# A change to a kernel

A Trainium2 kernel in Tile for eight cores. Each change is traced through the code before it is run; then its result is given, and at the end why.

## The inputs

From the reference program:

~~~python
D_MODEL = 1024
BATCH = 1
SEQ = 256
DEPTH = 2
CHUNK = 64
D_MIX = D_MODEL
N_SUB = 3
EPS = 1e-6
D_FF = ((8 * D_MODEL // 3 + 127) // 128) * 128
M_HEADS = 4
M_DQK = D_MODEL // 16
M_DV = D_MODEL // 8
M_WIDTH = M_HEADS * M_DV
GATE_CAP = 15.0
CONV_WIDTH = D_MODEL // 4
CONV_K = 3
A_HEADS = 4
A_KV_HEADS = 2
A_GROUP = A_HEADS // A_KV_HEADS
A_DH = D_MODEL // 16
A_WIDTH = A_HEADS * A_DH
WINDOW = 128
WIN_CHUNKS = WINDOW // CHUNK
N_BUCKETS = 32
MAX_DISTANCE = 128
SPLIT_SIZES = (M_HEADS * M_DQK, M_HEADS * M_DQK, M_WIDTH, M_HEADS, M_HEADS, M_WIDTH,
               CONV_WIDTH, CONV_WIDTH, CONV_WIDTH,
               A_HEADS * A_DH, A_KV_HEADS * A_DH, A_KV_HEADS * A_DH)
P_IN = sum(SPLIT_SIZES)
kernel_name = 'hybrid_mlstm_conv_swa_block'
_drawn_inputs = setup_float32
def setup_float32(seed: int = 0) -> dict:
    key = jax.random.key(0)
    ks = jax.random.split(key, 18)
    f32 = jnp.float32
    D = D_MODEL
    def nrm(k, shape, scale):
        return jax.random.normal(k, shape, f32) * scale
    return {
        'x': nrm(ks[0], (BATCH, SEQ, D), 1.0),
        'c': nrm(ks[1], (BATCH, D), 1.0),
        'ada_w': nrm(ks[2], (DEPTH, D, N_SUB * 3 * D), 0.5 * D ** -0.5),
        'ada_b': nrm(ks[3], (DEPTH, N_SUB * 3 * D), 0.01),
        'norm_pre': 1.0 + nrm(ks[4], (DEPTH, N_SUB, D), 0.05),
        'norm_post': 1.0 + nrm(ks[5], (DEPTH, N_SUB, D), 0.05),
        'ffn_w_gate': nrm(ks[6], (DEPTH, 2, D, D_FF), D ** -0.5),
        'ffn_w_up': nrm(ks[7], (DEPTH, 2, D, D_FF), D ** -0.5),
        'ffn_w_down': nrm(ks[8], (DEPTH, 2, D_FF, D), D_FF ** -0.5),
        'w_in': nrm(ks[9], (DEPTH, D, P_IN), D ** -0.5),
        'mlstm_igate_bias': nrm(ks[10], (DEPTH, M_HEADS), 0.1),
        'mlstm_fgate_bias': jnp.linspace(3.0, 6.0, M_HEADS, dtype=f32)[None, :]
                            + nrm(ks[11], (DEPTH, M_HEADS), 0.1),
        'mlstm_head_norm': 1.0 + nrm(ks[12], (DEPTH, M_WIDTH), 0.05),
        'conv_w': nrm(ks[13], (DEPTH, CONV_K, CONV_WIDTH), CONV_K ** -0.5),
        'attn_sinks': nrm(ks[14], (DEPTH, A_HEADS), 0.5),
        'rel_bias_table': nrm(ks[15], (N_BUCKETS, A_HEADS), 0.5),
        'w_out': nrm(ks[16], (DEPTH, D_MIX, D), D_MIX ** -0.5),
    }
def setup_float32(seed=0):
    import zlib
    import numpy as np
    out = dict(_drawn_inputs(seed))
    spreads = {}
    factors = {'mlstm_igate_bias': 64.0, 'attn_sinks': 8.0}
    for name, (base, spread) in spreads.items():
        noise = np.random.default_rng([zlib.crc32(name.encode()), seed]).standard_normal(out[name].shape)
        drawn = base * np.exp(spread * noise) if base else spread * noise
        out[name] = jnp.asarray(drawn.astype(out[name].dtype))
    for name, factor in factors.items():
        out[name] = (out[name] * factor).astype(out[name].dtype)
    return out
def setup_inputs():
    return {k: jnp.asarray(v).astype(jnp.bfloat16) for k, v in setup_float32(0).items()}
~~~

## The kernel

This version passes the check below. Parts that the changes do not touch are left out, as marked.

~~~python
import ml_dtypes
import numpy as np
import concourse.bass as bass
from concourse import mybir
BF = mybir.dt.bfloat16
F32 = mybir.dt.float32
I32 = mybir.dt.int32
A = mybir.AluOpType
AF = mybir.ActivationFunctionType
AX = mybir.AxisListType
RG = [list(range(8))]
EPS = 1e-6
NB = 2
T = 128
DFF = 2816
FS = DFF // 8
# ... lines 17 to 31 left out
def _consts():
    ident = np.eye(128, dtype=np.float32)
# ... lines 34 to 37 left out
    kc, qc = j // 64 - 2, i // 64
# ... lines 39 to 42 left out
def kernel(tc, ins, outs):
    nc = tc.nc
    V, S, PE, SP, G = nc.vector, nc.scalar, nc.tensor, nc.sync, nc.gpsimd
# ... lines 46 to 49 left out
    with ExitStack() as es:
        cst = es.enter_context(tc.sbuf_pool(name="cst", bufs=1))
        wk = es.enter_context(tc.sbuf_pool(name="wk", bufs=2))
# ... lines 53 to 56 left out
        def bank(tag, bufs, dt=F32):
            return psp.tile([128, 512 if dt == F32 else 1024], dt, name="ps_" + tag, tag=tag, bufs=bufs)
        def pa():
            return bank("A", 3)
        def pb():
            return bank("B", 2)
# ... lines 63 to 66 left out
        ident, trim, am = kcst[:, 0:128], kcst[:, 128:256], kcst[:, 256:512]
        ohb = cst.tile([32, 384], BF, name="ohb")
        ones = cst.tile([128, 128], BF, name="ones")
        o1024 = cst.tile([128, 128], BF, name="o1024")
        o128 = cst.tile([128, 128], BF, name="o128")
        onesf = cst.tile([128, 128], F32, name="onesf")
        kc = cst.tile([128, 2], F32, name="kc")
# ... lines 74 to 94 left out
        vr2 = cst.tile([72, 128], BF, name="vr2")
# ... lines 96 to 102 left out
        for s in range(4):
            wg.append(cst.tile([128, 8, FS], BF, name=f"wg{s}"))
            wu.append(cst.tile([128, 8, FS], BF, name=f"wu{s}"))
            wd.append(cst.tile([128, 3, 1024], BF, name=f"wd{s}"))
# ... lines 107 to 116 left out
        wo = [cst.tile([128, 1024], BF, name=f"wo{l}") for l in range(2)]
# ... lines 118 to 146 left out
        S.dma_start(out=kcst[:], in_=nc.inline_tensor(k_cst, name="k_cst")[:, :])
# ... lines 148 to 150 left out
        S.dma_start(out=vr1[0:72], in_=ins["ada_b"][0].rearrange("(k p) -> k p", p=128))
        S.dma_start(out=vr0[0:48], in_=ins["norm_pre"].rearrange("l s (k p) -> (l s k) p", p=128))
        S.dma_start(out=vr0[48:96], in_=ins["norm_post"].rearrange("l s (k p) -> (l s k) p", p=128))
        gs_b = cst.tile([128, 3, 8], BF, name="gs_b")
        gb = cst.tile([128, 2, 2], F32, name="gb")
        sk = cst.tile([128, 2, 2], F32, name="sk")
        nsk = cst.tile([128, 2, 2], F32, name="nsk")
# ... lines 158 to 171 left out
        def loads2():
            load_ada(0, 2)
            bias_back()
            load_ffn(1)
        def loads3():
            SP.dma_start(out=vr2[:], in_=ins["ada_b"][1].rearrange("(k p) -> k p", p=128))
            load_ada(1, 0)
            load_ffn(2)
            load_ada(1, 1)
            load_win(1)
            load_ada(1, 2)
            load_ffn(3)
# ... lines 184 to 187 left out
        def sigmoid(o, x, scale=-1.0):
# ... lines 189 to 192 left out
        pt = bank("T", 1, BF)
# ... lines 194 to 200 left out
        vc3 = cst.tile([128, 8], F32, name="vc3")
        vc2 = cst.tile([128, 72], F32, name="vc2")
        def vtrans(vc, vr, n):
            p = bank("T", 1, BF)
            PE.transpose(p[:, 0:n], vr[0:n], ident[0:n, 0:n])
            V.tensor_copy(vc[:, 0:n], p[:, 0:n])
# ... lines 207 to 209 left out
        def exchange(*xs_):
            outs_ = [x[0] for x in xs_]
            with tc.collective(replica_groups=RG, shared_outs=outs_, sems=len(xs_)) as cc:
                incs = []
                for (dst, src, kind), r in zip(xs_, cc.sems):
                    pat = {"repeat": "R p f -> S p R f"} if kind == "ag" else {"rearrange": "R p S f -> S p R f"}
                    incs.append(cc.remote_dma_broadcast_einops(dst, src, remote_sem=r, **pat))
                for (dst, src, kind), r, inc in zip(xs_, cc.sems, incs):
                    cc.wait_inc(r, inc, acquire=[dst])
        msg = {}
        def mods_mm(s):
            l, i = divmod(s, 3)
            pm = bank("T", 1)
            for q in range(3):
                for k in range(8):
                    PE.matmul(pm[:, q:q + 1], lhsT=adw[l][:, i, k, q * 128:q * 128 + 128], rhs=cT[:, k:k + 1], start=k == 0, stop=k == 7)
            ms = wk.tile([128, 3], F32, name="ms")
            V.tensor_copy(ms[:], pm[:, 0:3])
            mg = wk.tile([128, 8, 3], F32, name="mg")
            msg[s] = mg
            return (mg[:], ms[:], "ag")
        def mods_post(s):
            l, i = divmod(s, 3)
            vb = (vc1, vc2)[l]
            mm = wk.tile([128, 8, 3], F32, name="mm")
            V.tensor_tensor(mm[:], msg[s][:], vb[:, 24 * i:24 * i + 24].rearrange("p (r f) -> p r f", f=3), op=A.add)
            m = mm[:].rearrange("p r f -> p (r f)")
            V.scalar_tensor_tensor(av[:, s], m[:, 8:16], 1.0, vc0[:, 8 * s:8 * s + 8], op0=A.add, op1=A.mult)
            V.tensor_copy(bv[:, s], m[:, 0:8])
            V.scalar_tensor_tensor(cv[:, s], m[:, 16:24], 1.0, vc0[:, 48 + 8 * s:56 + 8 * s], op0=A.add, op1=A.mult)
# ... lines 240 to 259 left out
        def t816(nm, dt=F32):
            return wk.tile([128, 8, 16], dt, name=nm)
        def new_h(b):
            hsh[b] = wk.tile([128, 8, 16], BF, name=f"hsh{b}")
        def apply_h(b, s, xa, r):
            u = t816("hu")
            V.tensor_tensor(u[:], xa[:], tk(r[:]), op=A.mult)
            V.tensor_tensor(hsh[b][:], u[:], bk(bv[:, s]), op=A.add)
        ysrc = [None] * NB
        class Steps:
            def __init__(self, d):
                self.d = d
            def __call__(self, *names):
                for n in names:
                    if n in self.d:
                        self.d[n]()
        ALL = "total sq1 cy st1 ln1 ex1 tt x sq2 xa st2 ln2 ex2 u h".split()
        def P2(b, s, yr):
            st = {}
            def total():
                py = bank("Y", 2)
                for r in range(8):
                    PE.matmul(py[:, 0:128], lhsT=ident, rhs=yr[:, r], start=r == 0, stop=r == 7)
                st["py"] = py[:, 0:128].rearrange("p (k t) -> p k t", k=8)
                st["ps"] = bank("Y", 2)
            def stat():
                st["p"] = stats(st["sq"], st["ps"])
            def ln(nm):
                st["r"] = wk.tile([128, 16], F32, name="rs" + nm)
                S.activation(st["r"][:], st["p"][:, 0:16], AF.Ln, bias=kc[:, 0:1])
            def ex():
                S.activation(st["r"][:], st["r"][:], AF.Exp, scale=-0.5)
            def xa():
                st["xa"] = t816("xa")
                V.tensor_tensor(st["xa"][:], xT[b][:], bk(av[:, s + 1]), op=A.mult)
            def sqa():
                st["sq"] = sqr(st["py"], "a")
            def cy():
                st["cy"] = t816("cy")
                V.tensor_tensor(st["cy"][:], st["py"], bk(cv[:, s]), op=A.mult)
            def sqb():
                st["sq"] = sqr(xT[b][:], "b")
            def hu():
                st["u"] = t816("hu")
                V.tensor_tensor(st["u"][:], st["xa"][:], tk(st["r"][:]), op=A.mult)
            def hb():
                V.tensor_tensor(hsh[b][:], st["u"][:], bk(bv[:, s + 1]), op=A.add)
            def tt():
                st["tt"] = t816("tt")
                V.tensor_tensor(st["tt"][:], st["cy"][:], tk(st["r"][:]), op=A.mult)
            def xadd():
                V.tensor_tensor(xT[b][:], xT[b][:], st["tt"][:], op=A.add)
            d = dict(total=total, sq1=sqa, cy=cy, st1=stat, ln1=lambda: ln("a"), ex1=ex, tt=tt, x=xadd)
            if s < 5:
                d.update(sq2=sqb, xa=xa, st2=stat, ln2=lambda: ln("b"), ex2=ex, u=hu, h=hb)
            return Steps(d)
        def warm(n):
            p = bank("T", 1)
            for _ in range(n):
                PE.matmul(p[:, 0:512], lhsT=ident, rhs=kcst[:], start=True, stop=True)
        def down(b, wt, rhs):
            ys = wk.tile([128, 8, 8, 16], BF, name=f"ys{b}", bufs=1)
            ps = [pb(), pb()]
            for hb in range(2):
                for jj in range(4):
                    fb = hb * 4 + jj
                    PE.matmul(ps[hb][:, jj * 128:jj * 128 + 128], lhsT=wt(fb), rhs=rhs, start=True, stop=True)
                evac(ys, ps, hb)
            ysrc[b] = ys[:].rearrange("p s j i -> p s (j i)")
        def hblk(hT, k):
            return hT[:, :, k * 16:k * 16 + 16]
        def ffn1(b, s, f, hT, z):
            act = wk.tile([128, 3, 128], BF, name="act")
            g01, gu2, u01 = pa(), pa(), pa()
            def mm(o_, w, j):
                o, n = FBLK[j]
                for k in range(8):
                    PE.matmul(o_[0:n], lhsT=w[:, k, o:o + n], rhs=hblk(hT, k), start=k == 0, stop=k == 7)
            gc = wk.tile([128, 384], F32, name="gc")
            sg = wk.tile([128, 384], F32, name="sg")
            c01, c2 = (slice(0, 128), slice(0, 256)), (slice(0, 96), slice(256, 384))
            actf = act[:].rearrange("p j t -> p (j t)")
            def sig(c, i):
                if i == 0:
                    S.activation(sg[c], gc[c], AF.Exp, scale=-1.0)
                elif i == 1:
                    S.activation(sg[c], sg[c], AF.Ln, bias=1.0)
                else:
                    S.activation(sg[c], sg[c], AF.Exp, scale=-1.0)
            mm(g01[:, 0:128], wg[f], 0)
            mm(g01[:, 128:256], wg[f], 1)
            V.tensor_scalar(gc[c01], g01[c01], -80.0, None, op0=A.max)
            z("total", "sq1", "cy")
            mm(gu2[:, 0:128], wg[f], 2)
            sig(c01, 0)
            V.tensor_scalar(gc[c2], gu2[0:96, 0:128], -80.0, None, op0=A.max)
            sig(c01, 1)
            z("st1", "ln1")
            mm(u01[:, 0:128], wu[f], 0)
            sig(c01, 2)
            z("ex1")
            sig(c2, 0)
            V.tensor_tensor(gc[c01], gc[c01], sg[c01], op=A.mult)
            mm(u01[:, 128:256], wu[f], 1)
            sig(c2, 1)
            z("tt")
            sig(c2, 2)
            mm(gu2[:, 128:256], wu[f], 2)
            V.tensor_tensor(actf[c01], gc[c01], u01[c01], op=A.mult)
            z("x", "sq2")
            V.tensor_tensor(gc[c2], gc[c2], sg[c2], op=A.mult)
            z("xa")
            V.tensor_tensor(actf[c2], gc[c2], gu2[0:96, 128:256], op=A.mult)
            ys = wk.tile([128, 8, 8, 16], BF, name=f"ys{b}", bufs=1)
            ps = [pb(), pb()]
            def dn(hb, k):
                n = FBLK[k][1]
                for jj in range(4):
                    fb = hb * 4 + jj
                    PE.matmul(ps[hb][:, jj * 128:jj * 128 + 128], lhsT=wd[f][0:n, k, fb * 128:fb * 128 + 128], rhs=act[0:n, k], start=k == 0 and jj == 0, stop=k == 2, skip_group_check=True)
            dn(0, 0)
            dn(0, 1)
            z("st2", "ln2", "ex2", "u", "h")
            dn(1, 0)
            dn(0, 2)
            evac(ys, ps, 0)
            dn(1, 1)
            dn(1, 2)
            evac(ys, ps, 1)
            ysrc[b] = ys[:].rearrange("p s j i -> p s (j i)")
        def evac(ys, ps, hb):
            for eng, j0, j1 in (((S, 0, 4),), ((V, 0, 2), (S, 2, 4)))[hb]:
                dst = ys[:, :, hb * 4 + j0:hb * 4 + j1, :].rearrange("p s j i -> p j s i")
                src = ps[hb][:, j0 * 128:j1 * 128].rearrange("p (j s i) -> p j s i", j=j1 - j0, s=8)
                (S.copy if eng is S else V.tensor_copy)(dst, src)
        wrep = [cst.tile([128, 2, 8, 128], BF, name=f"wrep{l}") for l in range(2)]
        kT = [cst.tile([64, 256], BF, name=f"kT{l}") for l in range(2)]
        vv = [cst.tile([128, 2, 128], BF, name=f"vv{l}") for l in range(2)]
        Gc = [cst.tile([128, 256], F32, name=f"Gc{l}") for l in range(2)]
        Mx = [cst.tile([128, 256], F32, name=f"Mx{l}") for l in range(2)]
        acol = [cst.tile([128, 2], F32, name=f"acol{l}") for l in range(2)]
        uc = [cst.tile([128, 258], F32, name=f"uc{l}") for l in range(2)]
        akT = [cst.tile([128, 256], BF, name=f"akT{l}") for l in range(2)]
        vz = [cst.tile([128, 2, 192], BF, name=f"vz{l}") for l in range(2)]
        bias = cst.tile([128, 2, 256], F32, name="bias")
        for l in range(2):
            G.memset(uc[l][:, 0:2], 0.0)
            G.memset(vz[l][:], 0.0)
        bbs = []
        def bias_out():
            tb2 = cst.tile([32, 2], BF, name="tb2")
            V.tensor_copy(tb2[:], tb_[:, bass.ds(g2 * 2, 2)])
            for h in range(2):
                p = bank("T", 1)
                PE.matmul(p[:, 0:384], lhsT=tb2[:, h:h + 1].to_broadcast([32, 128]), rhs=ohb[:], start=True, stop=True)
                rb = wk.tile([128, 384], BF, name="rb")
                V.tensor_copy(rb[:], p[:, 0:384])
                SP.dma_start(out=drp[h], in_=rb[:])
        def bias_back():
            for h in range(2):
                bb = wk.tile([128, 256], BF, name="bb")
                SP.dma_start(out=bb[:], in_=bass.AP(drp, h * 128 * 384 + 127, [[383, 128], [1, 256]]))
                bbs.append(bb)
        def mixer_setup():
            for l in range(2):
                V.tensor_copy(gb[:, l, 0:1], gs_b[:, 0, bass.ds(h4 + 4 * l, 1)])
                V.tensor_copy(gb[:, l, 1:2], gs_b[:, 1, bass.ds(h4 + 4 * l, 1)])
                V.tensor_copy(sk[:, l], gs_b[:, 2, bass.ds(g2 * 2 + 4 * l, 2)])
            V.tensor_scalar(nsk[:], sk[:], -1.0, None, op0=A.mult)
            vtrans(vc3, vr3, 8)
        def make_wrep(l):
            for q in range(2):
                G.tensor_copy(wrep[l][:, q], w8[l][:, :, bass.ds(h4 + 4 * q, 1)].to_broadcast([128, 8, 128]))
# ... lines 433 to 611 stand in the diff
        for k in range(8):
            PE.transpose(px[:, k * 32:k * 32 + 32], xs[:, k * 128:k * 128 + 128], ident[0:32, 0:32])
        for b in range(NB):
            V.tensor_copy(xT[b][:], px[:, 0:256].rearrange("p (k b t) -> p k b t", k=8, b=2)[:, :, b])
        vtrans(vc1, vr1, 72)
        vtrans(vc0, vr0, 96)
        for q in (48, 64, 72, 88):
            V.tensor_scalar(vc0[:, q:q + 8], vc0[:, q:q + 8], 0.5, None, op0=A.mult)
        sqs = [sqr(xT[b][:], "b") for b in range(NB)]
        sts = [stats(q) for q in sqs]
        rss = [rsq(p, "b") for p in sts]
        loads1()
        mods_post(0)
        hT = [None, None]
        def new_hT(b):
            hT[b] = wk.tile([128, 8, 128], BF, name=f"hT{b}", tag=f"rx{b}")
            return (hT[b][:], hsh[b][:].rearrange("p k t -> p (k t)"), "ag")
        for b in range(NB):
            new_h(b)
            xa = t816("xa")
            V.tensor_tensor(xa[:], xT[b][:], bk(av[:, 0]), op=A.mult)
# ... lines 633 to 677 stand in the diff
            pt = bank("A", 3, BF)
            for k in range(8):
                PE.transpose(pt[0:16, k * 128:k * 128 + 128], xb[:, k], ident)
            xt = wk.tile([16, 1024], BF, name="xt", bufs=1)
            V.tensor_copy(xt[:, 0:512], pt[0:16, 0:512])
            S.copy(xt[:, 512:1024], pt[0:16, 512:1024])
            og = adw[b][0:16].rearrange("p a k f -> p (a k f)")[:, 0:8192].rearrange("p (r f) -> p r f", r=8)
            return og, (og, xt[:], "ag")
        def out_dst(b, og):
            SP.dma_start(out=out[0, b * 128:b * 128 + 128].rearrange("(r i) f -> i r f", i=16), in_=og)
        yr = wk.tile([128, 8, 128], BF, name="yr1", tag="rx1")
        xg0, ex0 = out_src(0)
        exchange((yr[:], ysrc[1], "a2a"), ex0)
        P2(1, 5, yr)(*ALL)
        out_dst(0, xg0)
        xg1, ex1 = out_src(1)
        exchange(ex1)
        out_dst(1, xg1)
~~~

## The check

Each version is built for the chip and then run in the instruction-level simulator with its race detector on. The run must end, and the outputs must be finite and agree with the reference within bounds. A version can fail by a data race, a semaphore race, a deadlock, NaN or inf, wrong values, a read of memory that it has not written, or a refusal by the build. The simulator fills memory that was never written with NaN and refuses most reads of bytes that still belong to an earlier tile. Tile gives a tile its slot at its first write; tiles of one tag take their slots in the order in which the code first writes them, while other ready work may be reordered; a deadlock over slots is found when the kernel is built.

## Change 1, to the kernel above

~~~diff
--- before.py
+++ after.py
@@ -433,179 +433,243 @@
         def proj(o_, w, hT):
             for k in range(8):
                 PE.matmul(o_, lhsT=w[:, k], rhs=hblk(hT, k), start=k == 0, stop=k == 7)
-        def mlstm(b, l, hT, mx, z):
+        class Lazy:
+            def __init__(self, make):
+                self.make, self.t = make, None
+            def __getitem__(self, k):
+                if self.t is None:
+                    self.t = self.make()
+                return self.t[k]
+        def sb(n, shape=(128, 128), dt=F32, **k):
+            return Lazy(lambda: wk.tile(list(shape), dt, name=n, **k))
+        def held(t):
+            G.memset(t[:, 0:1] if len(t.shape) == 2 else t[:, 0, 0:1], 0.0)
+            return t
+        def mlstm(b, l, hT, mx):
             tb = slice(b * 128, b * 128 + 128)
             w = win[l]
-            f128 = lambda n: wk.tile([128, 128], F32, name=n)
-            tf, ti, ab, jk, mt, fl, gs, da, ng = map(f128, ("tf", "ti", "ab", "jk", "mt", "fl", "gs", "da", "ng"))
-            pf, po, pv = pa(), pa(), pa()
-            proj(pf[:, 0:128], wrep[l][:, 1], hT)
-            V.tensor_scalar(tf[:], pf[:, 0:128], gb[:, l, 1:2], -600.0, op0=A.add, op1=A.max)
-            S.activation(tf[:], tf[:], AF.Exp, scale=-2.0 / 15)
-            proj(po[:, 0:128], wrep[l][:, 0], hT)
-            V.tensor_scalar(ti[:], po[:, 0:128], gb[:, l, 0:1], -600.0, op0=A.add, op1=A.max)
-            S.activation(tf[:], tf[:], AF.Ln, bias=1.0)
-            z("total")
-            S.activation(ti[:], ti[:], AF.Exp, scale=-2.0 / 15)
-            S.activation(tf[:], tf[:], AF.Exp, scale=-1.0)
-            z("sq1", "cy")
-            proj(pv[:, 0:128], w[:, :, 0:128], hT)
-            S.activation(tf[:], tf[:], AF.Exp, scale=-30.0, bias=kc[:, 1:2])
-            S.activation(ti[:], ti[:], AF.Ln, bias=1.0)
-            S.activation(tf[:], tf[:], AF.Ln, bias=1.0)
-            z("st1", "ln1")
-            S.activation(ti[:], ti[:], AF.Exp, scale=-1.0)
-            z("ex1")
-            proj(po[:, 128:256], w[:, :, 256:384], hT)
-            proj(po[:, 256:384], w[:, :, 128:256], hT)
-            qT = wk.tile([64, 128], BF, name="qT")
-            V.tensor_copy(qT[:], pv[0:64, 0:128])
-            V.tensor_copy(kT[l][:, tb], pv[64:128, 0:128])
-            gi = 0.0 if b == 0 else Gc[l][:, 127:128]
-            V.tensor_tensor_scan(Gc[l][:, tb], onesf[:], tf[:], gi, op0=A.mult, op1=A.add)
-            pc = pb()
-            for j in range(b + 1):
-                PE.matmul(pc[:, j * 128:j * 128 + 128], lhsT=kT[l][:, j * 128:j * 128 + 128], rhs=qT[:], start=True, stop=True)
-            V.scalar_tensor_tensor(ab[:], ti[:], 30.0, Gc[l][:, tb], op0=A.mult, op1=A.add)
-            z("tt")
-            vf = wk.tile([128, 128], BF, name="vf")
-            S.copy(vf[:], po[:, 128:256])
-            vt = bank("T", 1, BF)
-            PE.transpose(vt[:, 0:128], vf[:], ident)
-            mi = -1e30 if b == 0 else Mx[l][:, 127:128]
-            V.tensor_tensor_scan(Mx[l][:, tb], onesf[:], ab[:], mi, op0=A.mult, op1=A.max)
-            z("x", "sq2")
-            S.copy(vv[l][:, b], vt[:, 0:128])
-            V.tensor_tensor(mt[:], Mx[l][:, tb], trim, op=A.add)
-            V.scalar_tensor_tensor(jk[:], ab[:], 1.0, ident, op0=A.mult, op1=A.mult, accum_out=acol[l][:, b:b + 1])
-            D = wk.tile([128, 2, 128], F32, name="D")
-            if b == 1:
-                S.activation(D[:, 0], Mx[l][:, tb], AF.Exp, scale=-1.0, bias=acol[l][:, 0:1])
-            S.activation(D[:, b], mt[:], AF.Exp, scale=-1.0, bias=acol[l][:, b:b + 1])
-            V.tensor_tensor(fl[:], Gc[l][:, tb], Mx[l][:, tb], op=A.subtract)
-            z("st2", "ln2")
-            warm(2)
-            S.activation(fl[:], fl[:], AF.Exp, bias=kc[:, 1:2])
-            P = wk.tile([128, 2, 128], BF, name="P")
-            for j in range(b + 1):
-                V.scalar_tensor_tensor(P[:, j], pc[:, j * 128:j * 128 + 128], 0.125, D[:, j], op0=A.mult, op1=A.mult)
-            z("xa")
-            pq = pb()
-            pd, pn, pm = pc[:, 256:384], pq[:, 0:128], pq[:, 128:256]
-            for j in range(b + 1):
-                PE.matmul(pd, lhsT=ones[:], rhs=P[:, j], start=j == 0, stop=j == b)
-            for j in range(b + 1):
-                PE.matmul(pn, lhsT=vv[l][:, j], rhs=P[:, j], start=j == 0, stop=j == b)
-            z("ex2")
-            S.activation(da[:], pd, AF.Abs)
-            V.tensor_scalar(gs[:], po[:, 256:384], -80.0, None, op0=A.max)
-            z("u")
-            sn = wk.tile([128, 128], BF, name="sn")
-            S.activation(sn[:], pn, AF.Square)
-            V.tensor_tensor(da[:], da[:], fl[:], op=A.max)
-            PE.matmul(pm, lhsT=o128[:], rhs=sn[:], start=True, stop=True)
-            S.activation(gs[:], gs[:], AF.Exp, scale=-1.0)
-            V.scalar_tensor_tensor(da[:], da[:], EPS, da[:], op0=A.mult, op1=A.mult)
-            z("h")
-            V.tensor_tensor(da[:], da[:], pm, op=A.add)
-            S.activation(gs[:], gs[:], AF.Ln, bias=1.0)
-            S.activation(da[:], da[:], AF.Ln)
-            S.activation(gs[:], gs[:], AF.Exp, scale=-1.0)
-            S.activation(da[:], da[:], AF.Exp, scale=-0.5)
-            V.scalar_tensor_tensor(ng[:], pn, vc3[:, l:l + 1], gs[:], op0=A.mult, op1=A.mult)
-            V.tensor_tensor(mx[:], da[:], ng[:], op=A.mult)
-            warm(3)
-        def conv(b, l, hT, mx, z):
+            tf, ti, ab, jk, mt, fl, gs, da, ng = map(sb, ("tf", "ti", "ab", "jk", "mt", "fl", "gs", "da", "ng"))
+            D = sb("D", (128, 2, 128))
+            P = sb("P", (128, 2, 128), BF)
+            qT = sb("qT", (64, 128), BF)
+            vf = sb("vf", dt=BF)
+            sn = sb("sn", dt=BF)
+            if b == 0:
+                fl, gs = (held(wk.tile([128, 128], F32, name=n)) for n in ("fl", "gs"))
+                P = held(wk.tile([128, 2, 128], BF, name="P"))
+            else:
+                tf, ti = (held(wk.tile([128, 128], F32, name=n)) for n in ("tf", "ti"))
+            pf, pi_, po, pv, pk = (Lazy(pa) for _ in range(5))
+            if b == 0:
+                pi_, pk = po, pf
+            st = {}
+            def act(o, i, f, **k):
+                return lambda: S.activation(o[:], i[:], f, **k)
+            def qTc():
+                V.tensor_copy(qT[:], pv[0:64, 0:128])
+            def kTc():
+                V.tensor_copy(kT[l][:, tb], pv[64:128, 0:128])
+            def scG():
+                gi = 0.0 if b == 0 else Gc[l][:, 127:128]
+                V.tensor_tensor_scan(Gc[l][:, tb], onesf[:], tf[:], gi, op0=A.mult, op1=A.add)
+            def scM():
+                mi = -1e30 if b == 0 else Mx[l][:, 127:128]
+                V.tensor_tensor_scan(Mx[l][:, tb], onesf[:], ab[:], mi, op0=A.mult, op1=A.max)
+            def fpc():
+                for j in range(b + 1):
+                    PE.matmul(pk[:, 256 + j * 128:256 + j * 128 + 128], lhsT=kT[l][:, j * 128:j * 128 + 128], rhs=qT[:], start=True, stop=True)
+            def vtT():
+                st["vt"] = bank("T", 1, BF)
+                PE.transpose(st["vt"][:, 0:128], vf[:], ident)
+            def fD():
+                if b == 1:
+                    S.activation(D[:, 0], Mx[l][:, tb], AF.Exp, scale=-1.0, bias=acol[l][:, 0:1])
+                S.activation(D[:, b], mt[:], AF.Exp, scale=-1.0, bias=acol[l][:, b:b + 1])
+            def fP():
+                for j in range(b + 1):
+                    V.scalar_tensor_tensor(P[:, j], pk[:, 256 + j * 128:256 + j * 128 + 128], 0.125, D[:, j], op0=A.mult, op1=A.mult)
+            def pdn():
+                st["pq"] = bank("B", 2)
+                for c, lt in ((128, lambda j: ones[:]), (0, lambda j: vv[l][:, j])):
+                    for j in range(b + 1):
+                        PE.matmul(st["pq"][:, c:c + 128], lhsT=lt(j), rhs=P[:, j], start=j == 0, stop=j == b)
+            def pq(c):
+                return st["pq"][:, c:c + 128]
+            return Steps(dict(
+                pf=lambda: proj(pf[:, 0:128], wrep[l][:, 1], hT),
+                tfc=lambda: V.tensor_scalar(tf[:], pf[:, 0:128], gb[:, l, 1:2], -600.0, op0=A.add, op1=A.max),
+                pi=lambda: proj(pi_[:, 0:128], wrep[l][:, 0], hT),
+                tic=lambda: V.tensor_scalar(ti[:], pi_[:, 0:128], gb[:, l, 0:1], -600.0, op0=A.add, op1=A.max),
+                Ef=act(tf, tf, AF.Exp, scale=-2.0 / 15),
+                Lf=act(tf, tf, AF.Ln, bias=1.0),
+                Xf=act(tf, tf, AF.Exp, scale=-1.0),
+                E2f=act(tf, tf, AF.Exp, scale=-30.0, bias=kc[:, 1:2]),
+                L2f=act(tf, tf, AF.Ln, bias=1.0),
+                Ei=act(ti, ti, AF.Exp, scale=-2.0 / 15),
+                Li=act(ti, ti, AF.Ln, bias=1.0),
+                Xi=act(ti, ti, AF.Exp, scale=-1.0),
+                qk=lambda: proj(pv[:, 0:128], w[:, :, 0:128], hT),
+                v=lambda: proj(po[:, 128:256], w[:, :, 256:384], hT),
+                o=lambda: proj(po[:, 256:384], w[:, :, 128:256], hT),
+                qTc=qTc, kTc=kTc, G=scG, M=scM,
+                ab=lambda: V.scalar_tensor_tensor(ab[:], ti[:], 30.0, Gc[l][:, tb], op0=A.mult, op1=A.add),
+                pc=fpc,
+                vfc=lambda: S.copy(vf[:], po[:, 128:256]),
+                vtT=vtT,
+                vvc=lambda: S.copy(vv[l][:, b], st["vt"][:, 0:128]),
+                mt=lambda: V.tensor_tensor(mt[:], Mx[l][:, tb], trim, op=A.add),
+                jk=lambda: V.scalar_tensor_tensor(jk[:], ab[:], 1.0, ident, op0=A.mult, op1=A.mult, accum_out=acol[l][:, b:b + 1]),
+                D=fD,
+                fl=lambda: V.tensor_tensor(fl[:], Gc[l][:, tb], Mx[l][:, tb], op=A.subtract),
+                flE=act(fl, fl, AF.Exp, bias=kc[:, 1:2]),
+                P=fP, pdn=pdn,
+                abs=lambda: S.activation(da[:], pq(128), AF.Abs),
+                sn=lambda: S.activation(sn[:], pq(0), AF.Square),
+                pm=lambda: PE.matmul(pq(256), lhsT=o128[:], rhs=sn[:], start=True, stop=True),
+                gs0=lambda: V.tensor_scalar(gs[:], po[:, 256:384], -80.0, None, op0=A.max),
+                gs1=act(gs, gs, AF.Exp, scale=-1.0),
+                gs2=act(gs, gs, AF.Ln, bias=1.0),
+                gs3=act(gs, gs, AF.Exp, scale=-1.0),
+                dmax=lambda: V.tensor_tensor(da[:], da[:], fl[:], op=A.max),
+                dsq=lambda: V.scalar_tensor_tensor(da[:], da[:], EPS, da[:], op0=A.mult, op1=A.mult),
+                add=lambda: V.tensor_tensor(da[:], da[:], pq(256), op=A.add),
+                Ln=act(da, da, AF.Ln),
+                Exp=act(da, da, AF.Exp, scale=-0.5),
+                ng=lambda: V.scalar_tensor_tensor(ng[:], pq(0), vc3[:, l:l + 1], gs[:], op0=A.mult, op1=A.mult),
+                mx=lambda: V.tensor_tensor(mx[:], da[:], ng[:], op=A.mult),
+            ))
+        def conv(b, l, hT, mx):
             o = 2 + b * 128
             w = win[l]
-            pb3, pcx = pa(), pa()
-            proj(pb3[:, 0:128], w[:, :, 0:128], hT)
-            z("total", "sq1", "cy")
-            proj(pcx[:, 0:128], w[:, :, 128:256], hT)
-            z("st1", "ln1")
-            proj(pcx[:, 128:256], w[:, :, 256:384], hT)
-            z("ex1", "tt", "x", "sq2", "xa", "st2", "ln2", "ex2")
-            x_ = wk.tile([128, 128], F32, name="xsc")
-            S.copy(x_[:], pcx[:, 128:256])
+            pb3, pcx = Lazy(pa), Lazy(pa)
             u = uc[l]
-            V.tensor_tensor(u[:, o:o + 128], pcx[:, 0:128], x_[:], op=A.mult)
-            z("u", "h")
             cw = 2 + 3 * l
-            y = wk.tile([128, 128], F32, name="yc")
-            V.tensor_scalar(y[:], u[:, o:o + 128], vc3[:, cw + 2:cw + 3], None, op0=A.mult)
-            V.scalar_tensor_tensor(y[:], u[:, o - 1:o + 127], vc3[:, cw + 1:cw + 2], y[:], op0=A.mult, op1=A.add)
-            V.scalar_tensor_tensor(y[:], u[:, o - 2:o + 126], vc3[:, cw:cw + 1], y[:], op0=A.mult, op1=A.add)
-            V.tensor_tensor(mx[:], pb3[:, 0:128], y[:], op=A.mult)
-            warm(6)
-        def attn(b, l, hT, mx, z):
+            x_ = sb("xsc")
+            y = sb("yc")
+            def c2():
+                proj(pcx[:, 0:128], w[:, :, 128:256], hT)
+                proj(pcx[:, 128:256], w[:, :, 256:384], hT)
+            def fy():
+                V.tensor_scalar(y[:], u[:, o:o + 128], vc3[:, cw + 2:cw + 3], None, op0=A.mult)
+                V.scalar_tensor_tensor(y[:], u[:, o - 1:o + 127], vc3[:, cw + 1:cw + 2], y[:], op0=A.mult, op1=A.add)
+                V.scalar_tensor_tensor(y[:], u[:, o - 2:o + 126], vc3[:, cw:cw + 1], y[:], op0=A.mult, op1=A.add)
+                V.tensor_tensor(mx[:], pb3[:, 0:128], y[:], op=A.mult)
+            return Steps(dict(
+                c1=lambda: proj(pb3[:, 0:128], w[:, :, 0:128], hT),
+                c2=c2,
+                x=lambda: S.copy(x_[:], pcx[:, 128:256]),
+                u=lambda: V.tensor_tensor(u[:, o:o + 128], pcx[:, 0:128], x_[:], op=A.mult),
+                y=fy,
+            ))
+        def attn(b, l, hT, mx):
             tb = slice(b * 128, b * 128 + 128)
             w = win[l]
             nk = 128 * (b + 1)
             j0 = 256 - nk
-            p1, p2, p3 = pa(), pa(), pa()
-            qz = wk.tile([128, 2, 128], BF, name="qz")
-            V.memset(qz[:], 0.0)
-            proj(p1[:, 0:128], w[:, :, 128:256], hT)
-            S.copy(akT[l][0:64, tb], p1[0:64, 0:128])
-            S.copy(akT[l][64:128, tb], p1[0:64, 0:128])
-            z("total")
-            proj(p2[:, 0:128], w[:, :, 0:128], hT)
-            z("sq1", "cy")
-            V.tensor_copy(qz[0:64, 0], p2[0:64, 0:128])
-            V.tensor_copy(qz[64:128, 1], p2[64:128, 0:128])
-            z("st1", "ln1")
-            proj(p3[:, 0:128], w[:, :, 256:384], hT)
-            po, pcs = pb(), pb()
-            for h in range(2):
-                PE.matmul(pcs[:, h * 256:h * 256 + nk], lhsT=qz[:, h], rhs=akT[l][:, 0:nk], start=True, stop=True)
-            z("ex1", "tt", "x", "sq2")
-            vf = wk.tile([128, 128], BF, name="vf")
-            S.copy(vf[:], p3[:, 0:128])
-            pp = wk.tile([128, 2, 256], BF, name="pp")
-            ss = wk.tile([128, 2, 256], F32, name="ss", bufs=1)
-            m = wk.tile([128, 2, 2], F32, name="m")
-            rr = wk.tile([128, 2, 4], F32, name="rr")
-            if b == 0 and l == 0:
+            pcs, p2, p3 = Lazy(pa), Lazy(pa), Lazy(pa)
+            qz = sb("qz", (128, 2, 128), BF)
+            vf = sb("vfa", dt=BF)
+            pp = sb("pp", (128, 2, 256), BF, bufs=1)
+            if b == 0:
+                pp = held(wk.tile([128, 2, 256], BF, name="pp", bufs=1))
+            pT = sb("pT", (128, 2, 256), BF, bufs=1)
+            ss = sb("ss", (128, 2, 256), bufs=1)
+            m = sb("m", (128, 2, 2))
+            rr = sb("rr", (128, 2, 4))
+            st = {}
+            def kc_():
+                S.copy(akT[l][0:64, tb], p2[0:64, 0:128])
+                S.copy(akT[l][64:128, tb], p2[0:64, 0:128])
+            def qzc():
+                V.memset(qz[:], 0.0)
+                V.tensor_copy(qz[0:64, 0], p3[0:64, 0:128])
+                V.tensor_copy(qz[64:128, 1], p3[64:128, 0:128])
+            def fpc():
                 for h in range(2):
-                    V.tensor_tensor(bias[:, h], bbs[h][:], am, op=A.add)
-            V.scalar_tensor_tensor(ss[:, :, 0:nk], pcs[:].rearrange("p (h k) -> p h k", h=2)[:, :, 0:nk], 0.125, bias[:, :, j0:256], op0=A.mult, op1=A.add)
-            z("xa")
-            V.tensor_reduce(m[:, :, 0:1], ss[:, :, 0:nk], axis=AX.X, op=A.max)
-            V.scalar_tensor_tensor(m[:, :, 1], m[:, :, 0], -1.0, nsk[:, l], op0=A.mult, op1=A.min)
-            z("st2", "ln2", "ex2")
-            vt = bank("T", 1, BF)
-            PE.transpose(vt[:, 0:128], vf[:], ident)
-            V.tensor_copy(vz[l][:, b, 64:128], vt[:, 0:64])
-            warm(4)
-            for h in range(2):
-                S.activation(ss[:, h, 0:nk], ss[:, h, 0:nk], AF.Exp, bias=m[:, h, 1:2], accum_out=rr[:, h, 0:1])
-                S.activation(rr[:, h, 1:2], sk[:, l, h:h + 1], AF.Exp, bias=m[:, h, 1:2])
-            z("u", "h")
-            V.tensor_tensor(rr[:, :, 2], rr[:, :, 0], rr[:, :, 1], op=A.add)
-            V.reciprocal(rr[:, :, 3], rr[:, :, 2])
-            for h in range(2):
-                V.tensor_scalar(pp[:, h, 0:nk], ss[:, h, 0:nk], rr[:, h, 3:4], None, op0=A.mult)
-            pt = bank("T", 1, BF)
-            for h in range(2):
-                for j in range(b + 1):
-                    PE.transpose(pt[:, h * 256 + j * 128:h * 256 + j * 128 + 128], pp[:, h, j * 128:j * 128 + 128], ident)
-            pT = wk.tile([128, 2, 256], BF, name="pT")
-            V.tensor_copy(pT[:, :, 0:nk], pt[:, 0:512].rearrange("p (h k) -> p h k", h=2)[:, :, 0:nk])
-            for h in range(2):
-                for j in range(b + 1):
-                    c0 = 64 if h == 0 else 0
-                    PE.matmul(po[:, 0:128], lhsT=vz[l][:, j, c0:c0 + 128], rhs=pT[:, h, j * 128:j * 128 + 128], start=h == 0 and j == 0, stop=h == 1 and j == b)
-            V.tensor_copy(mx[:], po[:, 0:128])
-        def mix1(b, s, l, hT, z):
-            mx = wk.tile([128, 128], BF, name=f"mx{b}")
+                    PE.matmul(pcs[:, h * 256:h * 256 + nk], lhsT=qz[:, h], rhs=akT[l][:, 0:nk], start=True, stop=True)
+            def fss():
+                if b == 0 and l == 0:
+                    for h in range(2):
+                        V.tensor_tensor(bias[:, h], bbs[h][:], am, op=A.add)
+                V.scalar_tensor_tensor(ss[:, :, 0:nk], pcs[:].rearrange("p (h k) -> p h k", h=2)[:, :, 0:nk], 0.125, bias[:, :, j0:256], op0=A.mult, op1=A.add)
+            def vt():
+                st["vt"] = bank("T", 1, BF)
+                PE.transpose(st["vt"][:, 0:128], vf[:], ident)
+            def fmax():
+                V.tensor_reduce(m[:, :, 0:1], ss[:, :, 0:nk], axis=AX.X, op=A.max)
+                V.scalar_tensor_tensor(m[:, :, 1], m[:, :, 0], -1.0, nsk[:, l], op0=A.mult, op1=A.min)
+            def fex():
+                for h in range(2):
+                    S.activation(ss[:, h, 0:nk], ss[:, h, 0:nk], AF.Exp, bias=m[:, h, 1:2], accum_out=rr[:, h, 0:1])
+                    S.activation(rr[:, h, 1:2], sk[:, l, h:h + 1], AF.Exp, bias=m[:, h, 1:2])
+            def frr():
+                V.tensor_tensor(rr[:, :, 2], rr[:, :, 0], rr[:, :, 1], op=A.add)
+                V.reciprocal(rr[:, :, 3], rr[:, :, 2])
+            def fpp():
+                for h in range(2):
+                    V.tensor_scalar(pp[:, h, 0:nk], ss[:, h, 0:nk], rr[:, h, 3:4], None, op0=A.mult)
+            def fpt():
+                st["pt"] = bank("T", 1, BF)
+                for h in range(2):
+                    for j in range(b + 1):
+                        PE.transpose(st["pt"][:, h * 256 + j * 128:h * 256 + j * 128 + 128], pp[:, h, j * 128:j * 128 + 128], ident)
+            def fpo():
+                st["po"] = bank("B", 2)
+                for h in range(2):
+                    for j in range(b + 1):
+                        c0 = 64 if h == 0 else 0
+                        PE.matmul(st["po"][:, 0:128], lhsT=vz[l][:, j, c0:c0 + 128], rhs=pT[:, h, j * 128:j * 128 + 128], start=h == 0 and j == 0, stop=h == 1 and j == b)
+            return Steps(dict(
+                k=lambda: proj(p2[:, 0:128], w[:, :, 128:256], hT),
+                kc=kc_,
+                q=lambda: proj(p3[:, 0:128], w[:, :, 0:128], hT),
+                qzc=qzc,
+                v=lambda: proj(p2[:, 128:256], w[:, :, 256:384], hT),
+                vf=lambda: S.copy(vf[:], p2[:, 128:256]),
+                pc=fpc, ss=fss, vt=vt,
+                vzc=lambda: V.tensor_copy(vz[l][:, b, 64:128], st["vt"][:, 0:64]),
+                max=fmax, ex=fex, rr=frr, pp=fpp, pt=fpt,
+                pT=lambda: V.tensor_copy(pT[:, :, 0:nk], st["pt"][:, 0:512].rearrange("p (h k) -> p h k", h=2)[:, :, 0:nk]),
+                po=fpo,
+                mx=lambda: V.tensor_copy(mx[:], st["po"][:, 0:128]),
+            ))
+        ORDER = dict(
+            m=dict(
+                A="a.pf a.tfc a.Ef a.pi a.tic a.Lf z.total z.sq1 z.cy a.Ei a.Xf a.qk z.st1 a.E2f a.Li z.ln1 a.L2f z.ex1 a.Xi a.v a.o a.qTc a.kTc a.G z.tt a.ab z.x a.pc a.vfc a.vtT z.sq2 a.M z.xa a.vvc z.st2 W2 z.ln2 a.mt a.jk z.ex2 a.D z.u a.fl z.h a.gs0 a.P a.flE a.gs1 a.gs2 a.gs3",
+                B="a.pdn a.abs a.sn a.dmax a.ng a.pm a.dsq a.add a.Ln a.Exp a.mx b.pf b.tfc b.Ef b.pi b.tic b.Lf b.Ei b.Xf",
+                C="b.qk b.E2f b.Li b.L2f b.Xi b.v b.o b.qTc b.kTc b.G b.ab b.pc b.vfc b.vtT z.total b.M z.sq1 z.cy b.vvc b.mt b.jk z.st1 b.D z.ln1 b.fl b.gs0 z.ex1 b.P z.tt b.pdn z.x b.flE b.abs b.sn z.sq2 b.dmax b.pm z.st2 W2 z.xa b.dsq z.ln2 b.add b.gs1 z.ex2 b.gs2 b.Ln z.u b.gs3 b.Exp z.h b.ng b.mx",
+            ),
+            c=dict(
+                A="a.c1 z.total z.sq1 z.cy a.c2 z.st1 z.ln1 z.ex1 z.tt z.x z.sq2 z.xa z.st2 z.ln2 a.x z.ex2 z.u z.h a.u a.y W4",
+                B="",
+                C="b.c1 b.c2 b.x b.u b.y W4 z.total z.sq1 z.cy z.st1 z.ln1 z.ex1 z.tt z.x z.sq2 z.xa z.st2 z.ln2 z.ex2 z.u z.h",
+            ),
+            t=dict(
+                A="a.k a.kc z.total a.q z.sq1 z.cy a.qzc z.st1 z.ln1 a.v z.ex1 a.pc a.vf z.tt z.x z.sq2 a.vt z.xa a.ss z.st2 W2 z.ln2 a.max z.ex2 z.u z.h a.ex a.vzc a.rr a.pp",
+                B="a.pt a.pT a.po a.mx",
+                C="b.k b.kc b.q b.qzc b.v b.pc b.vf b.ss b.vt b.max b.ex b.vzc W2 z.total z.sq1 z.cy b.rr b.pp z.st1 z.ln1 z.ex1 b.pt z.tt z.x z.sq2 b.pT z.xa b.po z.st2 b.mx z.ln2 z.ex2 z.u z.h",
+            ),
+        )
+        def run(order, env):
+            for w in order.split():
+                if w[0] == "W":
+                    warm(int(w[1:]))
+                else:
+                    p, n = w.split(".")
+                    if p != "z":
+                        assert n in env[p].d, w
+                    env[p](n)
+        def arms(part, envs):
             with tc.If(pid < 4) as c1:
-                mlstm(b, l, hT, mx, z)
+                run(ORDER["m"][part], envs["m"])
             with c1.Else():
                 with tc.If(pid < 6) as c2:
-                    conv(b, l, hT, mx, z)
+                    run(ORDER["c"][part], envs["c"])
                 with c2.Else():
-                    attn(b, l, hT, mx, z)
-            down(b, lambda fb: wo[l][:, fb * 128:fb * 128 + 128], mx[:])
+                    run(ORDER["t"][part], envs["t"])
+        def roles(b, l, hT):
+            mx = held(wk.tile([128, 128], BF, name=f"mx{b}"))
+            return mx, {r: f(b, l, hT, mx) for r, f in (("m", mlstm), ("c", conv), ("t", attn))}
         m0 = mods_mm(0)
         exchange(m0)
         px = bank("T", 1, BF)
@@ -633,45 +697,70 @@
             apply_h(b, 0, xa, rss[b])
         exchange(new_hT(0), new_hT(1))
         warm(5)
-        extra = None
-        for n in range(12):
-            s, b = divmod(n, 2)
+        def a2a(b):
+            yr = wk.tile([128, 8, 128], BF, name=f"yr{b}", tag=f"rx{b}")
+            return yr, (yr[:], ysrc[b], "a2a")
+        def ffn_step(b, s, ex, z):
             l, i = divmod(s, 3)
-            p = n - 1
-            ex = []
-            if n >= 2:
-                ex.append(new_hT(b))
-            if n >= 1:
-                ps_, pb_ = divmod(p, 2)
-                yr = wk.tile([128, 8, 128], BF, name=f"yr{pb_}", tag=f"rx{pb_}")
-                ex.append((yr[:], ysrc[pb_], "a2a"))
-                if extra is not None:
-                    ex.append(extra)
-                exchange(*ex)
-                if n == 1 or n == 5:
-                    make_wrep(n // 4)
-                if extra is not None:
-                    mods_post(ps_ + 1)
-                if ps_ < 5:
-                    new_h(pb_)
-            extra = None
-            def mkz():
-                return P2(pb_, ps_, yr) if n >= 1 else Steps({})
-            if i == 1:
-                mix1(b, s, l, hT[b], mkz())
+            ffn1(b, s, 2 * l + i // 2, hT[b], z)
+        def next_mods(s):
+            if s == 5:
+                return []
+            if s == 2:
+                vtrans(vc2, vr2, 72)
+            return [mods_mm(s + 1)]
+        def tail_of(b, s, yr):
+            if s < 5:
+                new_h(b)
+            return P2(b, s, yr)
+        none = Steps({})
+        yr1 = None
+        for s in range(6):
+            l, i = divmod(s, 3)
+            z = none
+            if s > 0:
+                h0 = new_hT(0)
+                if i == 1:
+                    mx0, ra = roles(0, l, hT[0])
+                yr, e = a2a(1)
+                exchange(h0, e)
+                z = tail_of(1, s - 1, yr)
+            if i != 1:
+                ffn_step(0, s, None, z)
+                mm = next_mods(s)
+                warm(2)
+                if s == 0:
+                    bias_out()
+                    loads2()
+                    mixer_setup()
+                yr, e = a2a(0)
+                exchange(*([new_hT(1)] if s > 0 else []), e, *mm)
+                if s == 0:
+                    make_wrep(0)
+                if s == 2:
+                    make_wrep(1)
+                if mm:
+                    mods_post(s + 1)
+                z = tail_of(0, s, yr)
+                ffn_step(1, s, None, z)
+                warm(2)
+                if s == 0:
+                    loads3()
             else:
-                ffn1(b, s, 2 * l + i // 2, hT[b], mkz())
-            if b == 0 and s < 5:
-                if s == 2:
-                    vtrans(vc2, vr2, 72)
-                extra = mods_mm(s + 1)
-            warm(2)
-            if n == 0:
-                bias_out()
-                loads2()
-                mixer_setup()
-            if n == 1:
-                loads3()
+                arms("A", {r: dict(a=ra[r], z=z) for r in ra})
+                h1 = new_hT(1)
+                mx1, rb = roles(1, l, hT[1])
+                exchange(h1)
+                arms("B", {r: dict(a=ra[r], b=rb[r]) for r in ra})
+                down(0, lambda fb: wo[l][:, fb * 128:fb * 128 + 128], mx0[:])
+                mm = next_mods(s)
+                yr, e = a2a(0)
+                exchange(e, *mm)
+                z = tail_of(0, s, yr)
+                arms("C", {r: dict(b=rb[r], z=z) for r in ra})
+                mods_post(s + 1)
+                down(1, lambda fb: wo[l][:, fb * 128:fb * 128 + 128], mx1[:])
+                warm(1)
         def out_src(b):
             xb = t816("xb", BF)
             V.tensor_copy(xb[:], xT[b][:])
~~~

### Trace

1. The diff hunk by hunk.
   - Hunk 1 turns `mlstm`, `conv` and `attn` into tables of `Steps`. Tiles become `Lazy`, and `held` memsets a corner outside the branches. PSUM tags A (3), B (2) and T (1) are reused, and `vfa` is a new name.
   - `pp` and `pT` get `bufs=1`. The score products move to `pk[:, 256:...]`, and pd, pn and pm share one B bank.
   - `ORDER`, `run`, `arms` and `roles` replace `mix1` and split each mixer into parts A, B and C.
   - Hunk 2 replaces the loop over n by a loop over s. It has separate ffn and mixer paths, a new order of exchanges on rx0 and rx1, and new places for `mods_mm`, `mods_post`, `new_h`, `bias_out` and the loads.

2. Do any tiles cross the branches unsafely?
   - For `a` in the m role, part B reads `P` (`a.pdn`), `fl` (`a.dmax`) and `gs` (`a.ng`). All three are `held` for b == 0, so their first write is the memset outside the `If`.
   - For `b`, `tf` and `ti` are written in B (`b.tfc`, `b.tic`) and read in C (`b.E2f`, `b.Li`). They are held for b == 1.
   - In the t role `pp` crosses A to B and is held.
   - `pT`, `da`, `sn` and `ng` live inside one part. `mx` is held in `roles`.
   - Every crossing tile has its slot before the branch.

3. Do the A banks fit?
   - m, b=0: `pf` (also `pk`), `po` (also `pi_`) and `pv` make three.
   - m, b=1: `pf` and `pi_` finish in B at `b.tic`, and C uses `pv`, `po` and `pk`, again three.
   - `pk[:, 256 + j*128 ...]` ends at column 512 for j=1, which is exactly one bank.
   - t uses `pcs`, `p2` and `p3`.
   - c uses `pb3` and `pcx`.
   - The count never exceeds 3.

4. Do accumulation groups in a shared bank clear one another? The Trainium skill's PSUM page says a first matmul clears written bits over the whole bank, not the data. In `pdn` the loop over c finishes the group at 128 (j=0..b) before the group at 0 starts, and `pm` at 256 comes after `sn`. No partial sum is open when a start comes, and finished data stays.

5. T has one slot. In t part A the order is `a.vt ... W2 ... a.ex a.vzc`, so the warm tile is named before `vzc` reads `vt`. Is that a deadlock? The warm matmul needs the slot, which is freed once `vzc` has run. `vzc` needs only the transpose of `vt` and the long-standing `vz`, not the warm matmul. It is on the vector queue, and nothing written before it there needs the warm matmul, so there is no cycle. In m, `a.vvc` precedes W2. In t part C, `b.vzc` precedes W2.

6. Do all names resolve? `run` asserts `n in env[p].d` for a and b. The m strings use pf through mx, all keys of the table. The c strings use c1, c2, x, u, y. The t strings use k, kc, q, qzc, v, pc, vf, ss, vt, max, ex, vzc, rr, pp, pt, pT, po, mx. All are present. `B=""` for c gives an empty arm. The printed lines do not show whether the builder minds that, and nothing suggests it does.

7. rx slots, by hand.
   - rx0: hT0 (start), yr0 (s=0), hT0 (s=1), yr0 (s=1), hT0 (s=2), and so on, alternating.
   - The s=1 hT0 takes the first hT0's slot, whose last reader is `ffn_step(0, 0)`. The s=1 yr0 takes the s=0 yr0's slot, last read by `z.total` in `ffn_step(1, 0)`.
   - rx1: hT1, yr1 (s=1), hT1 (s=1), yr1 (s=2), and each replaced tile has been read.
   - `ysrc[1]` for `a2a(1)` comes from the preceding `ffn_step(1, ...)` or `down(1, ...)`.

8. Who writes the modulation vectors before the tails read them? `P2(b, s, yr)` reads `cv[:, s]` in `cy`, `av[:, s + 1]` in `xa` and `bv[:, s + 1]` in `hb`. The only printed writer of slices `av[:, s]`, `bv[:, s]` and `cv[:, s]` is `mods_post(s)`.
   - Start: `mods_post(0)` fills slice 0.
   - s=0, ffn path: `mm = next_mods(0)` and the exchange, then `mods_post(s + 1)` fills slice 1. Only then come `z = tail_of(0, s, yr)` and `ffn_step(1, s, None, z)`. The tail reads slice 1 after its write.
   - s=1, start: z = tail of (1, 0) reads slice 1 in part A, which is already written.

9. s=1, the rest of the mixer path. The lines are `exchange(e, *mm)`, `z = tail_of(0, s, yr)`, `arms("C", {r: dict(b=rb[r], z=z) for r in ra})`, and only then `mods_post(s + 1)`.
   - z is `P2(0, 1, yr)`. With s=1 < 5 its table includes `xa` and `h`.
   - Part C of each role runs `z.xa` and `z.h`, so `V.tensor_tensor(st["xa"][:], xT[b][:], bk(av[:, s + 1]), op=A.mult)` reads `av[:, 2]` and `hb` reads `bv[:, 2]`.
   - Slices 0 and 1 are all that have been written. `mods_post(2)` stands after the arms.

10. Could the scheduler lift `mods_post(2)` ahead? In traced order the read comes first and the write second, so the dependency is a write after a read, which holds `mods_post(2)` back until the arms have read. The old loop had `mods_post(ps_ + 1)` right after the exchange, before the tail was run. The order is therefore fixed the wrong way round. It repeats at s=4 with slice 5.

11. What does the read return? The allocation of `av` and `bv` is among the left-out lines, and no printed line gives slice 2 an earlier value. A persistent tile partly written by `mods_post(0)` and `mods_post(1)` already has its slot, and here no earlier tile had it, so the read is not of another tile's bytes. Never-written SBUF holds NaN in the simulator, so `xa` = xT * NaN is NaN. Then `hu`, `hb` and `hsh[0]` are NaN, and at s=2 `new_hT(0)` broadcasts it into `ffn_step(0, 2, ...)`. Every core takes one of the three arms, and all three run `z.xa`, so no core escapes.

12. Remaining places.
   - `vtrans(vc2, ...)` runs at s=2 before `mods_post(3)`.
   - `make_wrep(0)` comes after `mixer_setup` and `make_wrep(1)` before s=4.
   - `bias_back` precedes the first `fss`.
   - At s=5 `next_mods` returns an empty list and `mods_post` is skipped.
   - The final `a2a` for batch 1 follows `ffn_step(1, 5, ...)`.

13. Weighing. Banks, slots, names and crossing tiles close. The one certain fault is `mods_post(s + 1)` standing after `arms("C", ...)`, so the batch 0 tail of the first mixer uses modulation that does not exist yet. It can be described as a read of unwritten bytes, but the simulator fills those with NaN rather than refusing them. The forecast is that the build succeeds and the run fails with NaN appearing from `xa` in part C of s=1.

Verdict before the run: it produces NaN or inf (chance of passing: 4 in 100).

### Result

The version read memory that it had not written, or went out of bounds.

~~~text
concourse.bass_interp.WorkerFailure: Worker process crashed during simulation: 1 (exit code 1), 3 (exit code 1), 5 (exit code 1), 6 (exit code 1), 7 (exit code 1), 8 (exit code 1)
Worker 1 raised RuntimeError: Attempt to read data for sbuf tensor av_196 (id: 50) accessed memory that's uninitialized
(The other workers' errors are in this exception's `raised`, and on stderr.)
~~~

## Trying a fix

Steps 9 to 11 found this fault: `av_196` is `av`, and the slice that `z.xa` reads in part C before `mods_post(2)` is the uninitialized memory. The one printed error is worker 1's. Contrary to step 11, the simulator refuses the read instead of returning NaN.

~~~diff
--- before.py
+++ after.py
@@ -758,6 +758,6 @@
                 exchange(e, *mm)
                 z = tail_of(0, s, yr)
+                mods_post(s + 1)
                 arms("C", {r: dict(b=rb[r], z=z) for r in ra})
-                mods_post(s + 1)
                 down(1, lambda fb: wo[l][:, fb * 128:fb * 128 + 128], mx1[:])
                 warm(1)
~~~

`mods_post` now follows the exchange that delivers its message and precedes every arm of part C, so slices 2 and 5 are written before `z.xa` and `z.h` read them. The ffn path already has this order. No tile is added; `mm` and `mg` keep their turn. The remaining risk is a fault past s=1 that the early stop hid, chiefly in the slots or the exchanges, but the traced counts fit. Chance of passing: 85 in 100.

The patched version passed the check.

The pass confirms that the order of `mods_post(s + 1)` and `arms("C", ...)` was the fault and that the check finds no second one; the patched version was not run on a chip. The swap cures the fault and keeps the A, B and C split. A step just before `z.xa` in each C order would also put the write ahead of the reads.

## Why change 1 failed

The deciding rule comes from the run: a vector instruction's read of SBUF that was never written stops the simulator. From the code, a chip would be harmed too: `xa` would multiply by bytes the kernel never put there, and `hsh[0]` would carry them into the exchange (not run). In the kernel before the change, `mods_post(ps_ + 1)` followed the exchange and preceded the tail, which protected these lines.

The trace in hindsight. The cause was right; the predicted manner of failure was not. Steps 9 and 10 decided it, and both hold.

Step 11, "so `xa` = xT * NaN is NaN", is false: the read of `av` itself was refused, so the chain that follows it to s=2 never ran. Step 13, "the simulator fills those with NaN rather than refusing them", is false for the same reason, and so is the NaN that the verdict predicts.

Step 11 rested on the left-out allocation of `av`; the message settles that the bytes had no earlier writer. Step 6 left open the empty arm `B=""`; the patched version keeps it, so the check accepts it. Step 2, "Every crossing tile has its slot before the branch", overlooks `hsh[0]` in part C and `hsh[1]` in part A: `new_h` writes nothing, so in the mixer path the first write of each is `z.h` inside the arms, and `new_hT(0)` and `new_hT(1)` read them after the join. The patched version keeps that and passes, as did the kernel before the change with the same pattern.

To carry over. When a loop is reordered so that a deferred tail runs inside another block, list each per-step slice the tail reads (here `s` and `s + 1`) and confirm its writer is traced earlier on every branch; expect the simulator to refuse such an unwritten SBUF read, as it did here, before any NaN spreads.
